# A change to a kernel

A Trainium2 kernel in raw Bass. Each change is traced through the code before it is run; then its result is given, and at the end why.

## The inputs

From the reference program:

~~~python
D_MODEL = 1024
BATCH = 1
SEQ = 256
DEPTH = 2
MEM_LEN = 256
HEAD_DIM = 64
SELF_WIDTH = 3 * D_MODEL // 4
N_MOBA_HEADS = SELF_WIDTH // HEAD_DIM
N_DIFF_HEADS = SELF_WIDTH // (2 * HEAD_DIM)
N_MEM_HEADS = 4
MEM_WIDTH = N_MEM_HEADS * HEAD_DIM
A_IN = 3 * SELF_WIDTH + MEM_WIDTH
B_IN = SELF_WIDTH + MEM_WIDTH
D_FF = 4 * D_MODEL
MOBA_BLOCK = 256
MOBA_TOPK = 3
Q_BLOCK = 128
MOBA_Q_CHUNK = 32
ROPE_THETA = 10000.0
EPS = 1e-6
NEG = -1e30
N_A_LAYERS = DEPTH // 2
N_B_LAYERS = DEPTH - N_A_LAYERS
N_HEADS = 16
HEAD_DIM_2 = D_MODEL // N_HEADS
D_FF_2 = ((8 * D_MODEL // 3 + 127) // 128) * 128
CONV_WIDTH = 3
CHUNK = 64
N_A_LAYERS_2 = DEPTH // 2
N_B_LAYERS_2 = DEPTH - N_A_LAYERS_2
RMS_EPS = 1e-6
FORGET_BIAS = 3.0
_drawn_inputs = setup_inputs
def setup_inputs(seed=0):
    out = dict(first_inputs(seed))
    for name, value in second_inputs(seed + 1).items():
        if name != "x":
            out[name + "_2"] = value
    return out
def setup_inputs(seed=0):
    import zlib
    import numpy as np
    out = dict(_drawn_inputs(seed))
    spreads = {}
    factors = {'a_lambda': 4.633,
     'a_subln': 2.685,
     'a_mem_norm': 8.0,
     'kv_norm': 6.894,
     'b_norm_attn': 8.0,
     'b_mem_norm': 8.0,
     'b_norm_mlp': 3.401,
     'fox_pre_g_2': 2.785}
    for name, (base, spread) in spreads.items():
        noise = np.random.default_rng([zlib.crc32(name.encode()), seed]).standard_normal(out[name].shape)
        drawn = base * np.exp(spread * noise) if base else spread * noise
        out[name] = __import__('jax').numpy.asarray(drawn.astype(out[name].dtype))
    for name, factor in factors.items():
        out[name] = (out[name] * factor).astype(out[name].dtype)
    return out
~~~

## The kernel

This version passes the check below. Parts that the changes do not touch are left out, as marked.

~~~python
import math
from contextlib import ExitStack
import numpy as np
import concourse.bass as bass
from concourse import mybir
P = 128
D = 1024
TOK = 256
KT = D // P
HEAD = 64
SELF_W = 3 * D // 4
MEM_W = D - SELF_W
# ... lines 13 to 30 left out
TOKEN_K = {"out_sb": KT, "down_sb": D_FF2 // P, "out_fox": KT, "down_fox": D_FF2 // P}
TOKEN_WIDTH = D // 2
def token_units(name):
    k_tiles = range(0, TOKEN_K[name], 2)
# ... lines 35 to 38 left out
    plan, unit, tile = {}, 0, 0
# ... lines 40 to 42 left out
        plan[name] = dict(name=name, tiles=tiles, ks=ks, unit=unit, tile=tile, body=body, trips=tiles // body,
                          units=TOKEN_K.get(name, tiles * len(ks)), values=values)
# ... lines 45 to 47 left out
def value_units(name):
    units, first = [], 0
    for group, width in enumerate(VALUE_GROUPS[name]):
        per = D // width
# ... lines 52 to 59 left out
    plan, n, t, tiles, plain = {}, 0, 0, 0, 0
# ... lines 61 to 73 left out
        plan[name] = rows
    return plan
def build_program(nc, ins, out):
    f32, f32r = mybir.dt.float32, mybir.dt.float32r
    ALU, ACT, AX = mybir.AluOpType, mybir.ActivationFunctionType, mybir.AxisListType
    plan, heads = stream_plan(), attention_plan()
# ... lines 80 to 82 left out
    with ctx:
        def sb(name, shape, dt=f32):
            return ctx.enter_context(nc.sbuf_tensor(name, shape, dt))
        def sem(name):
            return ctx.enter_context(nc.semaphore(name))
        raw = sb("raw", [P, RING, KT * P])
        w_hi = sb("w_hi", [P, RING, KT * P], f32r)
        w_lo = sb("w_lo", [P, RING, KT * P], f32r)
        X = sb("X", [P, KT, TOK])
# ... lines 92 to 99 stand in the diff
        wf_hi = sb("wf_hi", [P, KT, P], f32r)
        wf_lo = sb("wf_lo", [P, KT, P], f32r)
        token_cols = sb("token_cols", [P, 16])
        sb("lead_ident", [P, 32])
# ... lines 104 to 124 left out
        log_ms = sb("log_ms", [P, TOK])
        rstd = sb("rstd", [P, TOK])
# ... lines 127 to 131 left out
        with ExitStack() as mlp:
# ... lines 133 to 136 left out
            prod = mlp_sb("prod", [P, 2, TOK])
        a_hi, a_lo = a[:, 0], a[:, 1]
# ... lines 139 to 144 left out
        u_buf = H[:, 0:4, :]
        m_buf = H[:, 4:6, :]
        gate = H[:, 6:8, :]
# ... lines 148 to 150 left out
        Z = sb("Z", [P, 16, TOK])
# ... lines 152 to 165 left out
        bank = [ctx.enter_context(nc.psum_tensor(f"bank{b}", [P, 2 * TOK], f32)) for b in range(8)]
# ... lines 167 to 179 left out
        units_done = sem("units_done")
        tile_out = sem("tile_out")
# ... lines 182 to 184 left out
        rstd_ready = sem("rstd_ready")
# ... lines 186 to 217 left out
        prod_ready = sem("prod_ready")
        a_hi_ready = sem("a_hi_ready")
# ... lines 220 to 238 left out
        xr_done = sem("xr_done")
        xr_out = sem("xr_out")
        gain_in = sem("gain_in")
# ... lines 242 to 247 stand in the diff
        y_first_ready = sem("y_first_ready")
        y_rstd = sem("y_rstd")
        x_new = sem("x_new")
# ... lines 251 to 254 left out
        OPERANDS = {"mem_a": (0, 1), "in_a": (8, 1), "mem_b": (16, 1), "up_a": (24, 1), "in_b": (32, 2),
                    "q_b": (33, 2), "up_b": (48, 1), "in_sb": (56, 1), "up_sb": (64, 1), "in_fox": (72, 2),
                    "q_fox": (73, 2), "up_fox": (88, 1)}
        GAIN_OF = {"mem_a": "a_mem_norm", "mem_b": "b_mem_norm", "in_a": "a_norm_attn", "up_a": "a_norm_mlp",
# ... lines 259 to 261 left out
        NORMS = {n: i for i, n in enumerate(
            ["in_a", "mem_a", "up_a", "in_b", "up_b", "in_sb", "final", "up_sb",
             "in_fox", "up_fox"])}
        MS_AFTER = {"in_a": 3, "up_a": 1, "in_b": 2, "up_b": 1, "in_sb": 3, "up_sb": 1, "in_fox": 3,
# ... lines 266 to 282 left out
        def operand_count(name, i, per, k):
            first, step = OPERANDS[name]
            return i * (per * step) + (first + step * k + 1)
        PRODUCTS = {"up_a": 0, "up_b": D_FF // P, "up_sb": 2 * D_FF // P, "up_fox": 2 * D_FF // P + D_FF2 // P}
# ... lines 287 to 292 stand in the diff
                          (0, 1): 3 if name.startswith("out") else 2, (1, 1): 4} for name in TOKEN_K}
        X_NEW = ((1, 2, 3, 6), (4, 5, 7, 8))
        MEMORY_K, LAST_K = (SELF_W // P, SELF_W // P + 1), SELF_W // P - 1
# ... lines 296 to 308 left out
        def in_turns(x):
            return x.rearrange("p (h a) -> p a h", h=2)
        def halves_of(x):
            return x.rearrange("p (h a) -> p h a", h=2)
        def product(b):
            return bank[b][:, 0:TOK].rearrange("p (a h) -> p h a", h=2)
        def conv_u(b):
            return bank[4 + b % 2][:, 0:TOK]
        def high_and_low(x, k):
            return x[:, :, k, :].rearrange("p s (h a) -> p s a h", h=2)
        def low_product(b):
            return bank[b][:, TOK:2 * TOK].rearrange("p (a h) -> p h a", h=2)
# ... lines 321 to 365 left out
        def _(sp):
# ... lines 367 to 379 left out
            def load(g, f, part, free, slot):
                at, k = sum(g["ks"][:part]), g["ks"][part]
# ... lines 382 to 384 left out
            def rotate(name, j):
# ... lines 386 to 389 left out
                at = 2 * (pair % 2)
# ... lines 391 to 394 left out
            def forget_rows(j):
# ... lines 396 to 400 left out
                at = 2 * (j % 2)
# ... lines 402 to 408 left out
            for name in order:
                g = plan[name]
                nk, body = len(g["ks"]), g["body"]
# ... lines 412 to 447 left out
            for piece in range(4):
                tt, half = piece // 2, piece % 2
                part = slice(half * TOKEN_WIDTH, (half + 1) * TOKEN_WIDTH)
# ... lines 451 to 454 left out
        def _(pe):
# ... lines 456 to 548 left out
            def token_gemm(name, src_hi, src_lo, operand_tile, start=0, stop=None):
# ... lines 550 to 562 left out
                for s, (group, k0) in list(enumerate(units))[start:stop]:
# ... lines 564 to 596 left out
                    last.then_inc(units_done, 1)
            def out_part(name, s, k_tiles):
                g = plan[name]
                slot, dst = (g["unit"] + s) % RING, bank[OUT_BANK[s]][:, 0:TOK]
                for k in k_tiles:
                    if k == MEMORY_K[0]:
                        pe.wait_ge(lo_ready, g["unit"] + s + 1)
                        if OUT_BANK[s] < 2:
                            pe.wait_ge(tile_out, g["tile"] + s - 1)
# ... lines 606 to 612 left out
                    if k == LAST_K:
                        last.then_inc(units_done, 1)
            def out_tiles(name, parts):
# ... lines 616 to 618 left out
                for s in range(RING, g["tiles"]):
                    slot, dst = (g["unit"] + s) % RING, bank[OUT_BANK[s % RING]][:, 0:TOK]
                    pe.wait_ge(lo_ready, g["unit"] + s + 1)
                    pe.wait_ge(tile_out, g["tile"] + s - RING + 1)
                    for k in range(KT):
                        w = slice(k * P, (k + 1) * P)
                        nc.tensor.matmul(dst, w_hi[:, slot, w], in_turns(o_hi[:, k, :]), start=k == 0, stop=False)
                        nc.tensor.matmul(dst, w_hi[:, slot, w], in_turns(o_lo[:, k, :]), start=False, stop=False)
                        last = nc.tensor.matmul(dst, w_lo[:, slot, w], in_turns(o_hi[:, k, :]), start=False, stop=k == KT - 1)
                    last.then_inc(units_done, 1)
            def gemm(name, src_hi, src_lo, operand_tile=None):
                g = plan[name]
                nk, body = len(g["ks"]), g["body"]
                banks = RING if nk == 1 else 2
                def trip(i, first=False, done=0):
                    for s in range(done, body * nk):
                        part, b = s % nk, s // nk % banks
                        if name == "mem_a" and s < 2:
                            pe.wait_ge(first_lo, s + 1)
                        else:
                            pe.wait_ge(lo_ready, i * (body * nk) + (g["unit"] + s + 1))
                        if part == 0 and g["tile"]:
                            pe.wait_ge(tile_out, i * body + (g["tile"] + s // nk - banks + 1))
# ... lines 642 to 647 stand in the diff
                            dst = bank[b][:, 0:TOK]
                            if name == "mem_a" and s < 2 and k == KT // 2:
                                pe.wait_ge(lo_ready, s + 1)
                            if s == 0 and operand_tile is not None:
# ... lines 652 to 659 stand in the diff
                                                        start=False, stop=False)
                                if not begin:
                                    last = nc.tensor.matmul(both, w_hi[:, slot, w], pair, start=False, stop=end)
                                continue
                            nc.tensor.matmul(dst, w_hi[:, slot, w], in_turns(src_hi[:, at + k, :]), start=begin, stop=False)
                            nc.tensor.matmul(dst, w_hi[:, slot, w], in_turns(src_lo[:, at + k, :]), start=False, stop=False)
                            last = nc.tensor.matmul(dst, w_lo[:, slot, w], in_turns(src_hi[:, at + k, :]), start=False,
                                                    stop=end)
                        last.then_inc(units_done, 1)
                        if first and s == MS_AFTER.get(name):
                            mean_square()
                def together():
                    units = MS_AFTER[name] + 1
                    first_rows(name)
                    for k in range(KT):
                        pe.wait_ge(h_hi, operand_count(name, 0, 0, k))
                        w = slice(k * P, (k + 1) * P)
                        for s in range(units):
                            if k == 0:
                                pe.wait_ge(lo_ready, g["unit"] + s + 1)
                                pe.wait_ge(tile_out, g["tile"] + s - banks + 1)
# ... lines 681 to 684 left out
                        for s in range(units):
# ... lines 686 to 688 left out
                            if k == KT - 1:
                                last.then_inc(units_done, 1)
# ... lines 691 to 693 left out
                    pe.wait_ge(tile_out, g["tile"] + units - banks + 1)
                    keep_warm(ones, 1)
                    trip(0, done=units)
                peeled = name in OPERANDS
                if name in TOGETHER:
                    together()
                elif peeled or g["trips"] == 1:
                    trip(0, peeled)
                if g["trips"] > 1:
                    with pe.Fori(1 if peeled else 0, g["trips"]) as i:
                        trip(i)
            def mean_square(columns=False):
                norm = list(NORMS)[n_ms[0]]
                if norm in TOKEN_NORMS:
                    pe.wait_ge(x_mean_ready, TOKEN_NORMS.index(norm) + 1)
                    pe.wait_ge(rstd_ready, n_ms[0])
                    for tt in range(2):
# ... lines 711 to 717 left out
                if n_ms[0]:
                    pe.wait_ge(rstd_ready, n_ms[0])
# ... lines 720 to 904 left out
        def run_projection(eng, name, lead, split, before=None, after=None, middle=None, opening=()):
            g = plan[name]
            nk, body = len(g["ks"]), g["body"]
            per = body * nk
            at = order.index(name)
            following = plan[order[at + 1]] if at + 1 < len(order) else None
            def trip(i, first, last):
                held = []
                start = 0
                if first and name in TOGETHER:
                    for what, s in opening:
                        if what == "split":
                            split(i, per, g["unit"] + s + lead, g["ks"][0])
                        elif what == "middle":
                            middle[s]()
                        else:
                            {"before": before, "after": after}[what](i, g["unit"] + s + 1, s, first)
# ... lines 922 to 928 stand in the diff
                    if not last or ahead < per:
                        split(i, per, g["unit"] + ahead, g["ks"][ahead % nk])
                    elif following is not None:
                        split(i, per, g["unit"] + ahead, following["ks"][(ahead - per) % len(following["ks"])])
                    if holds:
# ... lines 934 to 939 stand in the diff
                        for tile in held:
                            for work in (before, after):
                                if work is not None:
                                    work(*tile)
            peel = name in MS_AFTER
            if peel and g["trips"] > 1:
                trip(0, True, False)
# ... lines 947 to 955 left out
        def _(act):
            steps, n_norm, n_vt, n_columns, early = [0], [0], [0], [0], set()
            def link(instruction):
                steps[0] += 1
                instruction.then_inc(act_step, 1)
                act.wait_ge(act_step, steps[0])
            def split(i, per_trip, unit, k):
# ... lines 963 to 967 left out
                if unit >= RING:
                    act.wait_ge(units_done, i * per_trip + (unit - RING + 1))
                nc.scalar.copy(w_hi[:, slot, 0:k * P], raw[:, slot, 0:k * P]).then_inc(hi_ready, 1)
            def high(name, src, dst, i, per, k):
                nc.scalar.activation(dst[:, i * per + k, :], src[:, i * per + k, :], ACT.Identity,
                                     scale=gain(GAIN_OF[name], i * per + k)).then_inc(h_hi, 1)
# ... lines 974 to 989 left out
            def stream_tile(name, operands, norm, behind=None):
                per = plan[name]["body"]
                def tile(i, done, b, first):
                    act.wait_ge(tile_out, i * per + (plan[name]["tile"] + b + 1))
                    for operand, dst in operands:
                        high(operand, X, dst, i, per, b)
                    at = i * (per * TOK) + b * TOK
                    if norm == "in_sb":
                        x = X[:].rearrange("p k t -> p (k t)")[:, bass.ds(at, TOK)]
                        both_squared(x, joint_root[:, bass.ds(i * per + b, 1)], i, 2 * per, 2 * b)
                        if behind is not None and (i, b) == behind[:2]:
                            behind[2]()
                        return
                    squared(norm, X[:].rearrange("p k t -> p (k t)")[:, bass.ds(at, TOK)], i, per, b)
                return tile
            def token_stage(name, entry=()):
# ... lines 1006 to 1008 left out
                def output_squared(group, tt):
# ... lines 1010 to 1014 left out
                    nc.scalar.activation(junk, bank[TOKEN_BANK[group, tt]][:, 0:TOKEN_WIDTH], ACT.Square,
                                         scale=D ** -0.5,
                                         accum_out=y_part[:, group, tt:tt + 1]).then_inc(y_squared, 1)
                def output_scale(tt):
# ... lines 1019 to 1022 left out
                    nc.scalar.activation(y_scale[:, tt:tt + 1], y_log[:, tt:tt + 1], ACT.Exp,
                                         scale=-0.5).then_inc(y_rstd, 1)
# ... lines 1025 to 1042 left out
            def new_operands(t, operands):
                junk = square[:].rearrange("p b c -> p (b c)")
                for k in range(KT):
                    act.wait_ge(xt_done, KT * t + k + 1)
                    for operand, dst in operands:
                        nc.scalar.activation(dst[:, k, :], transposed_x(k), ACT.Identity,
                                             scale=gain(GAIN_OF[operand], k)).then_inc(h_hi, 1)
# ... lines 1050 to 1062 left out
            def out_projection(name, operand):
                g = plan[name]
                for s in range(g["tiles"]):
                    if s < RING:
                        split(0, RING, g["unit"] + s + RING, KT)
                    act.wait_ge(tile_out, g["tile"] + s + 1)
                    high(operand, X, h2_hi, 0, 0, s)
                    squared(operand, X[:, s, :], 0, 0, s)
                    if s >= RING:
# ... lines 1072 to 1081 stand in the diff
                nc.scalar.copy(a_hi[:, i * 2 + pair, :], prod[:, pair % 2, :]).then_inc(a_hi_ready, 1)
            def conv_gelu(name):
                base, tap0, first_tile = PRODUCTS[name], FIRST_TAP[name], plan[name]["tile"]
                layer = 0 if name == "up_sb" else 1
                def tile(i, done, b, first):
                    pair = b // 2
                    act.wait_ge(tile_out, i * 4 + (first_tile + b + 1))
                    act.wait_ge(prod_ready, i * 2 + (base + pair - 1))
                    nc.scalar.activation(c_buf2[:, b, :], conv_u(b), ACT.Identity,
                                         scale=conv[:, layer, 2, bass.ds(i * 4 + b, 1)],
                                         bias=conv[:, layer, 3, bass.ds(i * 4 + b, 1)]).then_inc(tap2_ready, 1)
                    if not (first and b < 2):
                        act.wait_ge(taps_done, i * 4 + (tap0 + b - 1))
                    nc.scalar.activation(m_buf[:, b % 2, :], conv_u(b), ACT.Identity,
                                         scale=conv[:, layer, 0, bass.ds(i * 4 + b, 1)]).then_inc(m_ready, 1)
                    if b % 2:
                        act.wait_ge(taps_done, i * 4 + (tap0 + b))
                        nc.scalar.activation(gate[:, pair, :], c_buf2[:, b - 1, :],
                                             ACT.Gelu_apprx_tanh).then_inc(gelu_ready, 1)
                        if not (first and b == 1):
                            conv_high(name, i, b - 1)
                return tile
            def project(name, before=None, after=None, middle=None):
                run_projection(act, name, RING, split, before, after, middle,
                               [("middle", 0), ("split", 0), ("middle", 1), ("after", 0), ("split", 1),
                                ("after", 1)])
            def norm_scale(columns=False):
                act.wait_ge(ms_done, n_norm[0] + 1)
                token = list(NORMS)[n_norm[0]] in TOKEN_NORMS
                scale = 1.0 if token else 1.0 / D
                eps = joint_eps if n_norm[0] == NORMS["in_sb"] else eps_col[:]
                dst = rstd_mem if n_norm[0] in (NORMS["mem_a"], NORMS["final"]) else rstd
                src = bank[6 if n_norm[0] == NORMS["final"] else 7][:, 0:TOK]
                if columns:
                    act.wait_ge(v_out, VALUE_PIECES * n_columns[0])
                    n_columns[0] += 1
                    link(nc.scalar.activation(log_ms_col[:], x_mean if token else bank[7][:, TOK:TOK + 2], ACT.Ln,
                                              scale=scale, bias=eps))
                    nc.scalar.activation(rstd_col[:], log_ms_col[:], ACT.Exp, scale=-0.5).then_inc(col_ready, 1)
# ... lines 1121 to 1127 stand in the diff
            def load_exp():
                nc.scalar.preload_act_table_set("natural_log_exp_and_others")
            def load_gate():
                act.wait_ge(prod_ready, PRODUCTS["up_b"] + D_FF // P)
# ... lines 1132 to 1140 left out
            def memory_squares(tiles):
                for k in tiles:
                    nc.scalar.activation(mem_square[:, k, :], ZM[:, k, :], ACT.Square).then_inc(sq_done, 1)
            def lambda_exponentials():
                act.wait_ge(lam_ready, 1)
                nc.scalar.activation(lam_exp[:], lam_sum[:], ACT.Exp).then_inc(lam_ready, 1)
            def values(name, middle=None):
                g = plan[name]
                units = value_units(name)
                for s, (group, first, width, k_tiles) in enumerate(units):
# ... lines 1151 to 1163 left out
                    if k_tiles.stop == KT:
                        act.wait_ge(units_done, g["unit"] + s + 1)
                        act.wait_ge(col_ready, n_columns[0])
                        for tt in range(2):
                            nc.scalar.activation(v_tok[:, tt, first:first + width],
                                                 bank[2 * group + tt][:, 0:width], ACT.Identity,
                                                 scale=rstd_col[:, tt:tt + 1]).then_inc(v_out, 1)
# ... lines 1171 to 1187 left out
            def attention(name):
# ... lines 1189 to 1238 left out
                def sub_scale(u):
# ... lines 1240 to 1243 left out
                    link(nc.scalar.activation(log_ms[:], bank[2][:, j % 2 * TOK:(j % 2 + 1) * TOK], ACT.Ln,
                                              scale=1.0 / (2 * HEAD), bias=eps_col[:]))
# ... lines 1246 to 1276 left out
            nc.scalar.copy(w_hi[:, 0, FIRST], raw[:, 0, FIRST]).then_inc(first_hi, 1)
# ... lines 1278 to 1282 left out
            nc.scalar.copy(w_hi[:, 0, FIRST.stop:], raw[:, 0, FIRST.stop:]).then_inc(hi_ready, 1)
# ... lines 1284 to 1287 left out
            nc.scalar.copy(w_hi[:, 1, FIRST], raw[:, 1, FIRST]).then_inc(first_hi, 1)
            nc.scalar.copy(w_hi[:, 1, FIRST.stop:], raw[:, 1, FIRST.stop:]).then_inc(hi_ready, 1)
# ... lines 1290 to 1301 left out
            for u in range(1, RING):
                for k in (2 * u - 2, 2 * u - 1):
                    squared("in_a", X[:, k, :], 0, 0, k)
                split(0, RING, RING + u, KT)
            for k in (6, 7):
                squared("in_a", X[:, k, :], 0, 0, k)
            values("in_a")
            fused("in_a", lambda s: query_key_tile("in_a", s), attention("in_a"), 3,
# ... lines 1310 to 1323 stand in the diff
            fused("in_sb", lambda s: query_key_tile("in_sb", s), attention("in_sb"), 3,
                  {(0, 0): lambda: residual_half(1),
                   (10, 1): lambda: split_early(plan["out_sb"]["unit"] + RING)})
            token_stage("out_sb")
            new_operands(0, [("up_sb", h2_hi)])
            project("up_sb", after=conv_gelu("up_sb"), middle=(norm_scale, load_gelu))
            token_stage("down_sb", {0: lambda: conv_high("up_sb", plan["up_sb"]["trips"], 0), 1: load_exp})
            new_operands(1, [("in_fox", h1_hi), ("q_fox", h2_hi)])
# ... lines 1332 to 1343 left out
        def _(dve):
            steps, early = [0], set()
            def link(instruction):
                steps[0] += 1
                instruction.then_inc(dve_step, 1)
                dve.wait_ge(dve_step, steps[0])
            def split(i, per_trip, unit, k):
# ... lines 1351 to 1355 left out
                nc.vector.tensor_tensor(w_lo[:, slot, 0:k * P], raw[:, slot, 0:k * P],
                                        w_hi[:, slot, 0:k * P].bitcast(f32), ALU.subtract).then_inc(lo_ready, 1)
# ... lines 1358 to 1361 left out
            def evict(name, s):
# ... lines 1363 to 1366 left out
                dst, scale = (Z[:, s, :] if s < 16 else None), rstd
                memory = s - (g["tiles"] - g["values"])
                if memory >= 0:
                    dst, scale = ZM[:, 4 + memory, :], rstd_mem
# ... lines 1371 to 1392 left out
            def second_half(u):
                dve.wait_ge(hi_ready, u + 1)
                nc.vector.tensor_tensor(w_lo[:, u, FIRST.stop:], raw[:, u, FIRST.stop:],
                                        w_hi[:, u, FIRST.stop:].bitcast(f32), ALU.subtract).then_inc(lo_ready, 1)
            def memory_sums():
                total = mem_square[:, KT // 2, :]
                dve.wait_ge(sq_done, KT * NORMS["mem_a"] + KT)
                for k in range(KT // 2 + 1, KT - 1):
                    link(nc.vector.tensor_tensor(total, total, mem_square[:, k, :], ALU.add))
                nc.vector.tensor_tensor(total, total, mem_square[:, KT - 1, :], ALU.add).then_inc(mem_added, 1)
            def scale_memory():
                dve.wait_ge(rstd_ready, NORMS["mem_a"] + 1)
                dve.wait_ge(h_lo, operand_count("mem_b", 0, 0, KT - 1))
                dve.wait_ge(sum_done, 2 * KT)
                for u in range(RING):
                    nc.vector.tensor_tensor(ZM[:, u, :], Z[:, 8 + u, :], rstd_mem[:],
                                            ALU.mult).then_inc(mem_scaled, 1)
            def take_memory(u):
                dve.wait_ge(units_done, u + 1)
                nc.vector.tensor_copy(halves_of(Z[:, 8 + u, :]), product(u)).then_inc(tile_out, 1)
            def low(name, src, dst_hi, dst_lo, i, per, k):
                at = i * per + k
                dve.wait_ge(h_hi, operand_count(name, i, per, k))
                nc.vector.scalar_tensor_tensor(dst_lo[:, at, :], src[:, at, :], gain(GAIN_OF[name], at),
                                               dst_hi[:, at, :].bitcast(f32), ALU.mult,
                                               ALU.subtract).then_inc(h_lo, 1)
# ... lines 1419 to 1429 stand in the diff
                        behind[2]()
                return tile
            def out_projection(name, operand):
                g = plan[name]
                for s in range(g["tiles"]):
                    dve.wait_ge(units_done, g["unit"] + s + 1)
                    x = halves_of(X[:, s, :])
                    nc.vector.tensor_tensor(x, product(OUT_BANK[s % RING]), x, ALU.add).then_inc(tile_out, 1)
# ... lines 1438 to 1441 left out
                low(operand, X, h2_hi, h2_lo, 0, 0, g["tiles"] - 1)
                split(0, RING, g["unit"] + g["tiles"] + RING - 2, KT)
            def split_product(i, per, m, slot, dst):
                dve.wait_ge(prod_ready, i * per + (m + 1))
                dve.wait_ge(a_hi_ready, i * per + (m + 1))
                nc.vector.tensor_tensor(a_lo[:, dst, :], prod[:, slot, :], a_hi[:, dst, :].bitcast(f32),
                                        ALU.subtract).then_inc(a_ready, 1)
            def relu(name):
# ... lines 1450 to 1462 stand in the diff
            def conv_taps(name):
                tap0, first_tile = FIRST_TAP[name], plan[name]["tile"]
                layer = 0 if name == "up_sb" else 1
                def before(i, done, b, first):
                    dve.wait_ge(units_done, done)
                    dve.wait_ge(rstd_ready, NORMS[name] + 1)
# ... lines 1469 to 1471 left out
                    nc.vector.tensor_tensor(halves_of(conv_u(b)), product(b), halves_of(rstd[:]),
                                            ALU.mult).then_inc(tile_out, 1)
                def after(i, done, b, first):
                    dve.wait_ge(m_ready, i * 4 + (tap0 + b + 1))
                    dve.wait_ge(tap2_ready, i * 4 + (tap0 + b + 1))
                    dve.wait_ge(tile_out, i * 4 + (first_tile + b + 1))
                    nc.vector.scalar_tensor_tensor(c_buf2[:, b, 1:TOK], conv_u(b)[:, 0:TOK - 1],
                                                   conv[:, layer, 1, bass.ds(i * 4 + b, 1)],
                                                   c_buf2[:, b, 1:TOK], ALU.mult, ALU.add).then_inc(tap1_ready, 1)
# ... lines 1481 to 1483 left out
            def project(name, before=None, after=None):
                run_projection(dve, name, RING - 1, split, before, after, None,
                               [("split", 0), ("before", 0), ("before", 1), ("split", 1), ("after", 0),
                                ("after", 1)])
            def join_gains():
                final, pre = (gains[:, GAINS.index(name), :] for name in ("final_norm", "sb_pre_g_2"))
                nc.vector.memset(joint_eps, EPS * EPS)
                nc.vector.tensor_tensor(joint_root, final, final, ALU.mult).then_inc(gain_squared, 1)
                nc.vector.tensor_tensor(joint_gain, final, pre, ALU.mult).then_inc(gain_joined, 1)
                dve.wait_ge(gain_joined, 1)
            def final_rows(tiles):
                dve.wait_ge(rstd_ready, NORMS["final"] + 1)
# ... lines 1496 to 1498 left out
            def token_stage(name, operands=(), entry=()):
# ... lines 1500 to 1502 left out
                def output(group, tt):
                    if tt == 0 and group == 0:
                        dve.wait_ge(gain_in, 32 if t < 2 else 64)
                    part = slice(group * TOKEN_WIDTH, (group + 1) * TOKEN_WIDTH)
# ... lines 1507 to 1509 left out
                def update(tt, first, width):
                    part = slice(first, first + width)
# ... lines 1512 to 1578 left out
            def attention(name):
# ... lines 1580 to 1614 left out
                def normalised(u):
# ... lines 1616 to 1623 left out
                    for qt, cols in enumerate(query_tiles(u)):
                        p = p_buf[:, n % 4, cols]
                        if second:
                            last = nc.vector.scalar_tensor_tensor(p, p, rcp[:, qt:qt + 1],
# ... lines 1628 to 1727 left out
            def lambda_sums():
                dve.wait_ge(consts_in, 16 * len(CONSTS))
                nc.vector.tensor_scalar(subln_s[:], subln[:], 1.0 - LAM_INIT, None, ALU.mult)
                for pair in range(2):
                    last = nc.vector.tensor_tensor(lam_prod[:, pair, :], lam_in[:, 2 * pair, :],
                                                   lam_in[:, 2 * pair + 1, :], ALU.mult)
                link(last)
                nc.vector.tensor_reduce(lam_sum[:], lam_prod[:], AX.X, ALU.add).then_inc(lam_ready, 1)
            def lambda_difference():
                dve.wait_ge(lam_ready, 2)
                link(nc.vector.tensor_tensor(neg_lam[:], lam_exp[:, 1:2], lam_exp[:, 0:1], ALU.subtract))
                nc.vector.tensor_scalar(neg_lam[:], neg_lam[:], -LAM_INIT, None, ALU.add).then_inc(lam_ready, 1)
                dve.wait_ge(lam_ready, 3)
            values("in_a", {1: lambda: memory_lows(0), 3: memory_sums, 4: lambda: memory_lows(KT // 2)})
            dve.wait_ge(tile_out, RING)
            fused("in_a", lambda s: query_key_tile("in_a", s), attention("in_a"), 3,
# ... lines 1744 to 1755 stand in the diff
                             6: lambda: final_rows(range(6, KT))})
            fused("in_sb", lambda s: query_key_tile("in_sb", s), attention("in_sb"), 3,
                  {(8, 0): lambda: split(0, RING, plan["out_sb"]["unit"] + RING - 2, KT),
                   (10, 0): lambda: split_early("out_sb"), (11, 0): lambda: split_early("out_sb", RING)})
            token_stage("out_sb", [("up_sb", h2_hi, h2_lo)])
            project("up_sb", *conv_taps("up_sb"))
            token_stage("down_sb", [("in_fox", h1_hi, h1_lo), ("q_fox", h2_hi, h2_lo)],
                        {0: lambda: conv_low("up_sb", plan["up_sb"]["trips"], 0)})
            values("in_fox")
            dve.wait_ge(f_logits, 1)
            dve.wait_ge(rstd_ready, NORMS["in_fox"] + 1)
            link(nc.vector.tensor_tensor(halves_of(f_x), product(6), halves_of(rstd[:]), ALU.mult))
            link(nc.vector.tensor_scalar(f_x, f_x, b_f[:], -1.0, ALU.add, ALU.mult))
            nc.vector.scalar_tensor_tensor(f_n, f_x, -1.0, f_x, ALU.mult, ALU.min).then_inc(f_abs, 1)
# ... lines 1770 to 1772 left out
            nc.vector.tensor_scalar(f_x, f_sum, 1.0 / SCALE, None, ALU.mult).then_inc(f_cum, 1)
# ... lines 1774 to 1778 left out
        def _(pool):
            steps, n_odd = [0], [0]
            def link(instruction):
                steps[0] += 1
                instruction.then_inc(pool_step, 1)
                pool.wait_ge(pool_step, steps[0])
            def sum_squares(norm):
# ... lines 1786 to 1789 left out
                def add(i, b, first):
# ... lines 1791 to 1801 left out
            def memory_sums():
# ... lines 1803 to 1808 left out
                nc.gpsimd.tensor_tensor(rstd_mem[:], rstd_mem[:], mem_square[:, 3, :],
                                        ALU.add).then_inc(sum_done, KT)
            def sum_both():
# ... lines 1812 to 1815 left out
                with pool.Fori(0, KT) as i:
                    for b, total in enumerate((sumsq, rstd_mem)):
                        pool.wait_ge(sq_done, i * 2 + (KT * n + b + 1))
                        pool.wait_ge(sum_done, i * 2 + (KT * n + b))
                        nc.gpsimd.tensor_tensor(total[:], total[:], square[:, b, :], ALU.add).then_inc(sum_done, 1)
            def rope(layer):
                for j in range(ROPE_PAIRS):
                    pair = ROPE_PAIRS * layer + j
                    z = Z[:, 2 + 2 * j:4 + 2 * j, :]
                    pool.wait_ge(tile_out, plan[("in_a", "in_b")[layer]]["tile"] + 2 * j + 4)
                    if pair:
                        pool.wait_ge(roped, pair)
                    nc.gpsimd.tensor_tensor(turned, z, rope_c[:].unsqueeze(1).broadcast_to([P, 2, TOK]),
                                            ALU.mult).then_inc(cos_done, 1)
            def stick_weights():
                for u in heads["stick"][:SUMMED]:
# ... lines 1832 to 1835 left out
                    nc.gpsimd.tensor_tensor(c, c, s_buf[:, n % 4, 0:whole], ALU.add).then_inc(arg_ready, 1)
            def forget_masks():
                for u in heads["forget"]:
                    n, j = u["n"], u["j"]
                    kept = forget_buf[:, n % 4, :].rearrange("p (a c) -> p a c", c=P)
                    pool.wait_ge(f_row_in[j % 2], 16 * (j // 2 + 1))
                    nc.gpsimd.tensor_tensor(kept[:, 2:4, :], kept[:, 0:2, :],
                                            mask_in[:, 0:P].unsqueeze(1).broadcast_to([P, 2, P]),
# ... lines 1844 to 1855 stand in the diff
                    for b in range(4):
                        pair = base + b // 2
                        pool.wait_ge(m_ready, i * 4 + (tap0 + b + 1))
                        pool.wait_ge(tap1_ready, i * 4 + (tap0 + b + 1))
                        c = c_buf2[:, b, 2:TOK]
                        nc.gpsimd.tensor_tensor(c, c, m_buf[:, b % 2, 0:TOK - 2], ALU.add).then_inc(taps_done, 1)
                        if b % 2:
                            pool.wait_ge(taps_done, i * 4 + (tap0 + b + 1))
                            pool.wait_ge(gelu_ready, i * 2 + (pair - PRODUCTS["up_sb"] + 1))
                            pool.wait_ge(a_ready, i * 2 + (pair + RING - 1))
                            nc.gpsimd.tensor_tensor(prod[:, b // 2, :], gate[:, b // 2, :], c_buf2[:, b, :],
                                                    ALU.mult).then_inc(prod_ready, 1)
# ... lines 1868 to 1913 left out
def kernel(**inputs):
# ... lines 1915 to 1941 left out
    def row(name):
        base, _, at = name.partition(".")
# ... lines 1944 to 1952 left out
    for at in (0, HEAD):
# ... lines 1954 to 1966 left out
~~~

## The check

Each version is built for the chip and then run in the instruction-level simulator with its race detector on. The run must end, and the outputs must be finite and agree with the reference within bounds. A version can fail by a data race, a semaphore race, a deadlock, NaN or inf, wrong values, a read of memory that it has not written, or a refusal by the build. The simulator fills memory that was never written with NaN and refuses most reads of bytes that still belong to an earlier tile.

## Change 1, to the kernel above

~~~diff
--- before.py
+++ after.py
@@ -92,8 +92,8 @@
         sb("lead_h1", [P, 48])
         h1_hi = sb("h1_hi", [P, KT, TOK], f32r)
         h1_lo = sb("h1_lo", [P, KT, TOK], f32r)
-        h2_hi = sb("h2_hi", [P, KT, TOK], f32r)
-        h2_lo = sb("h2_lo", [P, KT, TOK], f32r)
+        h2 = sb("h2", [P, 2, KT, TOK], f32r)
+        h2_hi, h2_lo = h2[:, 0], h2[:, 1]
         H = sb("H", [P, KT, TOK])
         ZM = sb("ZM", [P, KT, TOK])
         mv_tok = sb("mv_tok", [P, 2, 2, MEM_W])
@@ -242,6 +242,9 @@
         gain_squared = sem("gain_squared")
         gain_joined = sem("gain_joined")
         high_added = sem("high_added")
+        low_copied = sem("low_copied")
+        low_done = sem("low_done")
+        cut_off = sem("cut_off")
         mem_added = sem("mem_added")
         y_half = sem("y_half")
         y_squared = sem("y_squared")
@@ -287,6 +290,7 @@
         DOWN_OF = {"down_a": "up_a", "down_b": "up_b"}
         FIRST_TAP = {"up_sb": 0, "up_fox": 2 * D_FF2 // P}
         WIDE = {"down_a": 0, "down_b": D // P}
+        RELU = ("up_a", "up_b")
         OUT_BANK = (0, 1, 4, 5)
         FIRST = slice(0, KT * P // 2)
         SQUARED = {name: {(0, 0): 1, (1, 0): 2 if name.startswith("out") else 3,
@@ -642,6 +646,19 @@
                         at, slot, k_tiles = sum(g["ks"][:part]), (g["unit"] + s) % RING, g["ks"][part]
                         if name in DOWN_OF:
                             pe.wait_ge(a_ready, RING + PRODUCTS[DOWN_OF[name]] + at + k_tiles)
+                        if name in WIDE and part == nk - 1:
+                            both, dst = bank[b][:], bank[b][:, 0:TOK]
+                            for k in range(k_tiles):
+                                w = slice(k * P, (k + 1) * P)
+                                last = nc.tensor.matmul(both, w_hi[:, slot, w], high_and_low(a, at + k), start=False,
+                                                        stop=k == k_tiles - 1)
+                            last.then_inc(low_done, 1)
+                            for k in range(k_tiles):
+                                w = slice(k * P, (k + 1) * P)
+                                last = nc.tensor.matmul(dst, w_lo[:, slot, w], in_turns(src_hi[:, at + k, :]),
+                                                        start=False, stop=k == k_tiles - 1, skip_group_check=True)
+                            last.then_inc(units_done, 1)
+                            continue
                         for k in range(k_tiles):
                             w = slice(k * P, (k + 1) * P)
                             begin, end = part == 0 and k == 0, part == nk - 1 and k == k_tiles - 1
@@ -652,8 +669,8 @@
                                 pe.wait_ge(*operand_tile(k))
                             if first and s == 0:
                                 pe.wait_ge(h_lo, operand_count(name, 0, 0, k))
-                            if name in WIDE:
-                                both, pair = bank[b][:], high_and_low(a, at + k)
+                            if name in WIDE or name in RELU:
+                                both, pair = bank[b][:], high_and_low(a if name in WIDE else h2, at + k)
                                 if begin:
                                     nc.tensor.matmul(both, w_hi[:, slot, w], pair, start=True, stop=False)
                                 last = nc.tensor.matmul(dst, w_lo[:, slot, w], in_turns(src_hi[:, at + k, :]),
@@ -922,7 +939,7 @@
                     start = MS_AFTER[name] + 1
                 for s in range(start, per):
                     ahead = s + lead
-                    holds = first and name in MS_AFTER and s <= MS_AFTER[name]
+                    holds = first and name in MS_AFTER and name not in RELU and s <= MS_AFTER[name]
                     finished = (i, i * per + (g["unit"] + s + 1), s // nk, first)
                     if before is not None and s % nk == nk - 1 and not holds:
                         before(*finished)
@@ -934,6 +951,8 @@
                         held.append(finished)
                     elif after is not None and s % nk == nk - 1:
                         after(*finished)
+                    if first and name in RELU and s == MS_AFTER[name] and middle is not None:
+                        middle()
                     if holds and s == MS_AFTER[name]:
                         if middle is not None:
                             middle()
@@ -1072,10 +1091,17 @@
                         split(0, RING, g["unit"] + s + RING, KT)
             def relu(name):
                 base, first_tile = PRODUCTS[name], plan[name]["tile"]
-                def tile(i, done, b, first):
-                    act.wait_ge(tile_out, i * 4 + (first_tile + b + 1))
-                    nc.scalar.activation(a_hi[:, i * 4 + b, :], u_buf[:, b, :], ACT.Square).then_inc(a_hi_ready, 1)
-                return tile
+                def low_copy(i, done, b, first):
+                    act.wait_ge(units_done, done)
+                    act.wait_ge(tile_out, i * 4 + (first_tile + b - 1))
+                    nc.scalar.copy(m_buf[:, b % 2, :], bank[b][:, TOK:2 * TOK]).then_inc(low_copied, 1)
+                def tile_before(i, done, b, first):
+                    if not (first and b == 0):
+                        relu_high(name, i, b - 1)
+                return low_copy, tile_before
+            def relu_high(name, i, b):
+                act.wait_ge(prod_ready, i * 4 + (PRODUCTS[name] + b + 1))
+                nc.scalar.copy(a_hi[:, i * 4 + b, :], prod[:, b % 2, :]).then_inc(a_hi_ready, 1)
             def conv_high(name, i, b):
                 pair = b // 2 - 1
                 act.wait_ge(prod_ready, i * 2 + (PRODUCTS[name] + pair + 1))
@@ -1121,7 +1147,8 @@
                 if n_norm[0] == NORMS["final"]:
                     act.wait_ge(rstd_ready, n_norm[0])
                 link(nc.scalar.activation(log_ms[:], src, ACT.Ln, scale=scale, bias=eps))
-                nc.scalar.activation(dst[:], log_ms[:], ACT.Exp, scale=-0.5).then_inc(rstd_ready, 1)
+                power = -1.0 if list(NORMS)[n_norm[0]] in RELU else -0.5
+                nc.scalar.activation(dst[:], log_ms[:], ACT.Exp, scale=power).then_inc(rstd_ready, 1)
                 n_norm[0] += 1
             def load_gelu():
                 nc.scalar.preload_act_table(ACT.Gelu_apprx_tanh)
@@ -1310,14 +1337,16 @@
                   {(0, 0): norm_scale, (0, 1): lambda_exponentials,
                    (1, 1): lambda: copy_values(mv_tok[:, 0], 0, 2)})
             out_projection("out_a", "up_a")
-            project("up_a", after=relu("up_a"), middle=norm_scale)
+            project("up_a", *relu("up_a"), middle=norm_scale)
+            relu_high("up_a", plan["up_a"]["trips"] - 1, 3)
             project("down_a", before=stream_tile("down_a", [("in_b", h1_hi), ("q_b", h2_hi)], "in_b"))
             values("in_b")
             copy_values(mv_tok[:, 1], 0, 2)
             fused("in_b", lambda s: query_key_tile("in_b", s), attention("in_b"), 2)
             out_projection("out_b", "up_b")
-            project("up_b", after=relu("up_b"), middle=norm_scale)
+            project("up_b", *relu("up_b"), middle=norm_scale)
             join_gains()
+            relu_high("up_b", plan["up_b"]["trips"] - 1, 3)
             load_gate()
             project("down_b", before=stream_tile("down_b", [("in_sb", h1_hi)], "in_sb", (1, 1, gate_high)))
             values("in_sb")
@@ -1419,11 +1448,18 @@
             def residual(name, operands, behind=None):
                 per = plan[name]["body"]
                 def tile(i, done, b, first):
+                    x, y, scale = X[:, i * per + b, :], m_buf[:, b, :], halves_of(rstd[:])
+                    added = i * (3 * per) + 3 * (WIDE[name] + b)
+                    dve.wait_ge(rstd_ready, NORMS[DOWN_OF[name]] + 1)
+                    dve.wait_ge(low_done, i * per + (WIDE[name] + b + 1))
+                    nc.vector.tensor_tensor(halves_of(y), low_product(b), scale, ALU.mult).then_inc(high_added, 1)
+                    dve.wait_ge(high_added, added + 1)
+                    nc.vector.tensor_tensor(x, x, y, ALU.add).then_inc(high_added, 1)
+                    dve.wait_ge(high_added, added + 2)
                     dve.wait_ge(units_done, done)
-                    x = halves_of(X[:, i * per + b, :])
-                    nc.vector.tensor_tensor(x, product(b), x, ALU.add).then_inc(high_added, 1)
-                    dve.wait_ge(high_added, i * per + (WIDE[name] + b + 1))
-                    nc.vector.tensor_tensor(x, low_product(b), x, ALU.add).then_inc(tile_out, 1)
+                    nc.vector.tensor_tensor(halves_of(y), product(b), scale, ALU.mult).then_inc(high_added, 1)
+                    dve.wait_ge(high_added, added + 3)
+                    nc.vector.tensor_tensor(x, x, y, ALU.add).then_inc(tile_out, 1)
                     for operand, hi, lo in operands:
                         low(operand, X, hi, lo, i, per, b)
                     if behind is not None and (i, b) == behind[:2]:
@@ -1450,13 +1486,16 @@
                 base = PRODUCTS[name]
                 def before(i, done, b, first):
                     dve.wait_ge(units_done, done)
-                    dve.wait_ge(rstd_ready, NORMS[name] + 1)
+                    dve.wait_ge(low_copied, i * 4 + (base + b + 1))
                     dve.wait_ge(a_ready, i * 4 + (base + b + 1))
-                    nc.vector.scalar_tensor_tensor(halves_of(u_buf[:, b, :]), product(b), 0.0, halves_of(rstd[:]),
-                                                   ALU.max, ALU.mult).then_inc(tile_out, 1)
+                    low = m_buf[:, b % 2, :].rearrange("p (a h) -> p h a", h=2)
+                    nc.vector.tensor_tensor(halves_of(u_buf[:, b, :]), product(b), low, ALU.add).then_inc(tile_out, 1)
                 def after(i, done, b, first):
-                    split_product(i, 4, base + b, b % 2, i * 4 + b)
+                    if not (first and b == 0):
+                        relu_low(name, i, b - 1)
                 return before, after
+            def relu_low(name, i, b):
+                split_product(i, 4, PRODUCTS[name] + b, b % 2, i * 4 + b)
             def conv_low(name, i, b):
                 pair = b // 2 - 1
                 split_product(i, 2, PRODUCTS[name] + pair, pair % 2, i * 2 + pair)
@@ -1744,12 +1783,14 @@
                   {(0, 0): scale_memory, (0, 1): lambda_sums, (1, 1): lambda_difference, (10, 1): lambda: split_early("out_a")})
             out_projection("out_a", "up_a")
             project("up_a", *relu("up_a"))
+            relu_low("up_a", plan["up_a"]["trips"] - 1, 3)
             project("down_a", before=residual("down_a", [("in_b", h1_hi, h1_lo), ("q_b", h2_hi, h2_lo)]))
             values("in_b")
             fused("in_b", lambda s: query_key_tile("in_b", s), attention("in_b"), 2,
                   {(9, 0): lambda: split_early("out_b")})
             out_projection("out_b", "up_b")
             project("up_b", *relu("up_b"))
+            relu_low("up_b", plan["up_b"]["trips"] - 1, 3)
             join_gains()
             project("down_b", before=residual("down_b", [("in_sb", h1_hi, h1_lo)], (2, 0, gate_low)))
             values("in_sb", {4: lambda: final_rows(range(0, 3)), 5: lambda: final_rows(range(3, 6)),
@@ -1844,12 +1885,14 @@
                                             ALU.add).then_inc(f_ready, 1)
             def relu(name):
                 base, first_tile = PRODUCTS[name], plan[name]["tile"]
-                with pool.Fori(0, plan[name]["trips"]) as i:
+                for i in range(plan[name]["trips"]):
                     for b in range(4):
                         pool.wait_ge(tile_out, i * 4 + (first_tile + b + 1))
                         pool.wait_ge(a_ready, i * 4 + (base + b + RING - 1))
-                        nc.gpsimd.tensor_tensor(prod[:, b % 2, :], u_buf[:, b, :], u_buf[:, b, :],
-                                                ALU.mult).then_inc(prod_ready, 1)
+                        u = u_buf[:, b, :]
+                        nc.gpsimd.tensor_scalar(u, u, 0.0, None, ALU.max).then_inc(cut_off, 1)
+                        pool.wait_ge(cut_off, i * 4 + (base + b + 1))
+                        nc.gpsimd.tensor_tensor(prod[:, b % 2, :], u, u, ALU.mult).then_inc(prod_ready, 1)
             def conv_products(name):
                 base, tap0 = PRODUCTS[name], FIRST_TAP[name]
                 def trip(i):
~~~

### Trace

1. The hunks in order.
   - `h2` becomes one tile whose halves are `h2_hi` and `h2_lo`, the same bytes in total.
   - New semaphores are `low_copied`, `low_done` and `cut_off`. A new tuple is `RELU`.
   - `gemm`: the last part of a `WIDE` unit issues its 512-column products first (`low_done`), then its `w_lo` products (`units_done`). `RELU` names use the 512-column form on `h2`.
   - `run_projection`: `RELU` names no longer hold tiles back, and `middle` runs after unit `MS_AFTER`.
   - ACT `relu`: it copies the low half of bank b into `m_buf`. `relu_high` copies `prod` to `a_hi` one tile late.
   - `norm_scale`: power -1 for `RELU`.
   - ACT program: `relu_high` of the last tile, which for `up_b` stands after `join_gains()`.
   - DVE `residual`: four steps through `m_buf`, scaled by `rstd`.
   - DVE `relu`: it adds the two halves, and `relu_low` runs one tile late.
   - DVE program: `relu_low` of the last tile, which for `up_b` stands before `join_gains()`.
   - Pool: an in-place max on `u_buf`, then the square.

2. `h2` layout. `high_and_low(h2, k)` takes `x[:, :, k, :]`, giving [P, 2, 256] rearranged to s, a, h: 512 fp32 columns, one 2 KiB bank. For s == 0 of the first trip PE waits for `h_lo` at tile k before the pair is read. Later units follow in PE order. Both halves are written by then.

3. Up-projection accumulation. At k=0 the wide matmul has `start=True`, then `w_lo`·high goes into columns 0:256. For k=1..7 `w_lo` comes first, then the wide product, and k=7 has stop on the wide one. One start per bank clears both halves. The high half holds hi·hi + lo·hi, the low half hi·lo. The sum is the product previously formed.

4. Arithmetic of the scale. Since rstd is positive, relu(x·r)² equals relu(x)²·r². `power = -1.0` gives r² as exp(-ln(ms+eps)). The residual multiplies the down product by `rstd[:]`. It waits for `rstd_ready` at `NORMS[DOWN_OF[name]] + 1`. The per-token factor commutes with the down product, so the formula holds.

5. Reuse of `m_buf` in the up-projection. Tile b=2 of trip 0 overwrites slot 0, which DVE read for b=0. ACT waits for `tile_out` first_tile+1, which is DVE's tile 0. At i=1, b=0 it waits first_tile+3, meaning tile 2, the last user of slot 0. DVE waits for `low_copied` at 4i+base+b+1, one per tile, before reading. For `up_b` the base is 32 and `up_a` made 32 copies. The DVE sum has one PSUM input and one SBUF input. The reuse is closed by those two waits.

6. `prod`, `a_ready` and the delay. Pool at tile b waits for `a_ready` base+b+3, which counts tile b-2 on top of the initial 4. `relu_low(b-2)` is issued at DVE's tile b-1, before anything of tile b+1, so it arrives. DVE's `before(b)` wants tile b-4, issued at tile b-3. At i≥1, b=0, `relu_low(name, i, -1)` waits for `prod_ready` 4i+base and uses slot -1 % 2 = 1 and index 4i-1, the right tile. The steady state runs.

7. Pool's in-place max. `cut_off` is waited at 4i+base+b+1 before the square, one increment per tile, as two Pool operations on the same bytes may need. `u_buf` slot b is rewritten by DVE only after `a_ready` of four tiles back, which follows the square. The loop is unrolled in Python, so 32 tiles just lengthen the stream.

8. `middle` for `RELU`. PE issues `mean_square()` after unit 1, and ACT runs `norm_scale` after its work for unit 1. DVE's relu no longer needs `rstd`, so units 0 and 1 leave without it. No cycle appears here.

9. Residual counts. `per` is 2, with banks 0 and 1. For down_a, trip i, b: `added` is 6i+3b, with three increments per tile on `high_added`. For down_b, `WIDE` is 8, so it starts at 24, equal to the 8·3 increments of down_a. The waits match.

10. Does the residual's early read meet PE in the same bank? After `low_done`, DVE reads `low_product(b)`, columns 256:512, while PE goes on with `w_lo` products into columns 0:256 of the same bank. The PSUM page of the Trainium skill says such overlap collides by bank and quadrant, disjoint columns included. The bytes do not overlap. Whether the race detector judges by bank is not settled by the printed lines. The passing code places halves `j % 2` of bank 2 side by side, but its waits are left out. This stays a real hazard.

11. The tail of `up_a`. After the project, ACT issues `relu_high(..., 3)` directly and DVE issues `relu_low(..., 3)`. DVE waits for `a_hi_ready` 32, and ACT supplies it once Pool's `prod_ready` is 32. Pool needs only tiles already added. It ends.

12. The tail of `up_b`. DVE order: `relu_low("up_b", ..., 3)`, then `join_gains()`. `split_product` waits for `a_hi_ready` at 64. The 64th increment comes from ACT's `relu_high("up_b", ..., 3)`, which ACT issues after its own `join_gains()`. What does ACT's `join_gains` wait for? Its body is left out. DVE's version forms `joint_root` as final·final and raises `gain_squared`, while `joint_eps` is EPS². ACT later uses `joint_root` as the scale inside a Square. For the joint norm the scale must be the square root of final² + EPS, so a root must be taken of what DVE wrote. That is ACT's part, and its input exists only after `gain_squared`, raised in DVE's `join_gains`.

13. Following that through: ACT stands at `gain_squared`; DVE stands at `a_hi_ready` 64 with the count at 63; `gain_squared` lies behind it in DVE order. Neither moves. PE then stalls in down_b. Before the change the 64th high copy was inside `project("up_b")`, ahead of ACT's `join_gains`, so the cycle is new and independent of timing.

14. Weighing. The bank overlap of step 10 comes earlier in program time but counts only if the check works by bank. The cycle of steps 12 and 13 holds on every schedule, with only ACT's omitted wait inferred from the data it must use. The forecast is that the run stops at the end of `up_b`, with ACT and DVE waiting on each other.

Verdict before the run: it deadlocks (chance of passing: 4 in 100).

### Result

The version failed with a data race.

~~~text
PsumBankConflict: PSUM bank conflict (core 0): DVE READ(bank0) and the earlier PE WRITE(bank0) both use PSUM bank 0, partitions 0-31, and nothing orders them: the earlier instruction is PE instruction #1501 and engine DVE is only synchronized with PE instructions through #1493.
Prior Instruction I-2256 :  PE Matmult out=[dt.float32@bank0_set:[[512, 128], [1, 256]]] in=[dt.float32r@a_set+7936:[[16384, 128], [1, 128], [128, 2]], dt.float32r@w_lo_set+3968:[[4096, 128], [1, 128]]] start_tensor_calc=False stop_tensor_calc=True tile_size=(128, 128) tile_position=(0, 0)  update:S[units_done]++1
Current Instruction I-10104 : DVE TensorTensor wait:S[low_done]>=R[DVE_tmp_10101] out=[dt.float32@H_set+1024:[[2048, 128], [1, 256]]] in=[dt.float32@bank0_set+256:[[512, 128], [1, 2], [2, 128]], dt.float32@rstd_set:[[256, 128], [1, 256]]] op=AluOpType.mult  update:S[high_added]++1
~~~

## Trying a fix

Step 10 names it: in bank 0 the `w_lo` products, PE #1494 to #1501, follow `low_done` at #1493, the count behind DVE's early read. That read must wait for `units_done`. The order of `relu_high` and `join_gains()`, steps 12 and 13, is also mended.

~~~diff
--- before.py
+++ after.py
@@ -1346,6 +1346,6 @@
             out_projection("out_b", "up_b")
             project("up_b", *relu("up_b"), middle=norm_scale)
+            relu_high("up_b", plan["up_b"]["trips"] - 1, 3)
             join_gains()
-            relu_high("up_b", plan["up_b"]["trips"] - 1, 3)
             load_gate()
             project("down_b", before=stream_tile("down_b", [("in_sb", h1_hi)], "in_sb", (1, 1, gate_high)))
@@ -1453,9 +1453,9 @@
                     dve.wait_ge(rstd_ready, NORMS[DOWN_OF[name]] + 1)
                     dve.wait_ge(low_done, i * per + (WIDE[name] + b + 1))
+                    dve.wait_ge(units_done, done)
                     nc.vector.tensor_tensor(halves_of(y), low_product(b), scale, ALU.mult).then_inc(high_added, 1)
                     dve.wait_ge(high_added, added + 1)
                     nc.vector.tensor_tensor(x, x, y, ALU.add).then_inc(high_added, 1)
                     dve.wait_ge(high_added, added + 2)
-                    dve.wait_ge(units_done, done)
                     nc.vector.tensor_tensor(halves_of(y), product(b), scale, ALU.mult).then_inc(high_added, 1)
                     dve.wait_ge(high_added, added + 3)
~~~

The moved wait puts both reads of the bank after PE's last write, and `tile_out` still guards its reuse. No count changes. The swap lets ACT give `a_hi_ready` 64 before it waits for anything from DVE's `join_gains()`; that ACT waits there is likely, as its body is left out. The remaining risk is a fault behind the first, such as the bounds or an omitted user of `m_buf`. Chance of passing: 84 in 100.

The patched version passed the check.

The run confirms the two reorderings together; the patched version was not run on a chip. The patch cures the fault: `units_done` now stands before both reads of the bank. It gives up the overlap of the low half's scaling and addition with the `w_lo` products, and leaves the `low_done` wait redundant. The swap in ACT rests on the left-out body of `join_gains`, and no run tested it alone.

## Why change 1 failed

The deciding rule is on the Trainium skill's page "PSUM — Partial Sum Buffer": two engines conflict by bank and quadrant, whatever the columns. Before the change, `dve.wait_ge(units_done, done)` stood ahead of both reads of the bank, so PE's last product came first.

A chip would be harmed too wherever the two overlap in time. That page measured a TensorE write against a VectorE read in one bank and quadrant as raising `PSUM_COLLISION`, with colliding reads mostly returning wrong data.

The trace in hindsight. Step 10 found the exact pair but left it open: "Whether the race detector judges by bank is not settled by the printed lines." The skill's rule that it cited, disjoint columns included, made the overlap a fault of the kernel and not only a doubt, and the check lists a data race as a failure. Step 14 then ranked the deadlock first, although PE and DVE meet the conflict in `down_a`, before the end of `up_b`, as that step itself noted. The verdict of a deadlock was wrong: the run stopped at the bank conflict.

The cycle of steps 12 and 13 is likely real, but no run showed it, and ACT's wait inside `join_gains` was inferred. The patched version cannot have it: ACT makes its last high copy before its `join_gains()`, so DVE's `relu_low` no longer depends on it. The counts in steps 5, 6, 9 and 11 hold on recount.

To carry over. When a consumer of PSUM is released before a unit's last matmul, list every later PE write to that bank up to PE's next wait that the consumer's own signal must meet, and judge the overlap by bank and quadrant, not by columns. With two faults found, and the earlier one well supported, forecast the one that the run reaches first.
